# A change to a kernel

A Trainium2 kernel in raw Bass. Each change is traced through the code before it is run; then its result is given, and at the end why.

## The inputs

From the reference program:

~~~python
D_MODEL = 1024
BATCH = 1
SEQ = 512
DEPTH = 2
DEC_BATCH = 8
DEC_SEQ = 4
PAST_LEN = 2048
PAGE_SIZE = 128
HEAD_DIM = 64
N_Q_HEADS = 12
N_KV_HEADS = 4
GQA_GROUP = N_Q_HEADS // N_KV_HEADS
WINDOW = 128
Q_BLOCK = WINDOW
ROPE_THETA = 10000.0
CONV_CH = N_Q_HEADS * HEAD_DIM
CONV_W = 3
N_MEM = 256
N_X_HEADS = 4
X_DIM = N_X_HEADS * HEAD_DIM
D_FF = 4 * D_MODEL
N_MIXERS = 2
N_ATT_LAYERS = (DEPTH + 1) // 2
N_CONV_LAYERS = DEPTH // 2
ATT_IN = N_Q_HEADS * HEAD_DIM + 2 * N_KV_HEADS * HEAD_DIM + X_DIM
CONV_IN = 3 * CONV_CH + X_DIM
MIX_OUT = CONV_CH + X_DIM
EPS = 1e-6
NEG = -1e30
kernel_name = "hybrid_swa_sink_shortconv_memxattn_step"
_drawn_inputs = setup_inputs
def setup_inputs(seed: int = 0) -> dict:
    key = jax.random.key(seed)
    ks = jax.random.split(key, 24)
    f32 = jnp.float32
    def nrm(k, shape, scale=1.0):
        return jax.random.normal(k, shape, f32) * scale
    def gain(k, shape):
        return 1.0 + 0.05 * jax.random.normal(k, shape, f32)
    return {
        "x_prompt": nrm(ks[0], (BATCH, SEQ, D_MODEL)),
        "x_sample": nrm(ks[1], (DEC_BATCH, DEC_SEQ, D_MODEL)),
        "mem_prompt": nrm(ks[2], (BATCH, N_MEM, D_MODEL)),
        "cache_swa_k": nrm(ks[3], (N_ATT_LAYERS, DEC_BATCH, WINDOW, N_KV_HEADS, HEAD_DIM)),
        "cache_swa_v": nrm(ks[4], (N_ATT_LAYERS, DEC_BATCH, WINDOW, N_KV_HEADS, HEAD_DIM)),
        "state_conv": nrm(ks[5], (N_CONV_LAYERS, DEC_BATCH, CONV_W - 1, CONV_CH)),
        "cache_mem_k": nrm(ks[6], (DEPTH, DEC_BATCH, N_MEM, N_X_HEADS, HEAD_DIM)),
        "cache_mem_v": nrm(ks[7], (DEPTH, DEC_BATCH, N_MEM, N_X_HEADS, HEAD_DIM)),
        "norm_mix": gain(ks[8], (DEPTH, D_MODEL)),
        "w_in_att": nrm(ks[9], (N_ATT_LAYERS, D_MODEL, ATT_IN), D_MODEL ** -0.5),
        "q_norm_att": gain(ks[10], (N_ATT_LAYERS, HEAD_DIM)),
        "k_norm_att": gain(ks[11], (N_ATT_LAYERS, HEAD_DIM)),
        "sinks": nrm(ks[12], (N_ATT_LAYERS, N_Q_HEADS), 0.5),
        "w_in_conv": nrm(ks[13], (N_CONV_LAYERS, D_MODEL, CONV_IN), D_MODEL ** -0.5),
        "conv_w": nrm(ks[14], (N_CONV_LAYERS, CONV_W, CONV_CH), CONV_W ** -0.5),
        "norm_mem": gain(ks[15], (DEPTH, D_MODEL)),
        "w_mem_kv": nrm(ks[16], (DEPTH, D_MODEL, 2 * X_DIM), D_MODEL ** -0.5),
        "q_norm_x": gain(ks[17], (DEPTH, HEAD_DIM)),
        "k_norm_x": gain(ks[18], (DEPTH, HEAD_DIM)),
        "w_out": nrm(ks[19], (DEPTH, MIX_OUT, D_MODEL), MIX_OUT ** -0.5),
        "norm_mlp": gain(ks[20], (DEPTH, D_MODEL)),
        "w_up": nrm(ks[21], (DEPTH, D_MODEL, D_FF), D_MODEL ** -0.5),
        "w_down": nrm(ks[22], (DEPTH, D_FF, D_MODEL), D_FF ** -0.5),
    }
def setup_inputs(seed=0):
    import zlib
    import numpy as np
    out = dict(_drawn_inputs(seed))
    spreads = {}
    factors = {'q_norm_att': 5.609, 'sinks': 8.0, 'q_norm_x': 8.0}
    for name, (base, spread) in spreads.items():
        noise = np.random.default_rng([zlib.crc32(name.encode()), seed]).standard_normal(out[name].shape)
        drawn = base * np.exp(spread * noise) if base else spread * noise
        out[name] = __import__('jax').numpy.asarray(drawn.astype(out[name].dtype))
    for name, factor in factors.items():
        out[name] = (out[name] * factor).astype(out[name].dtype)
    return out
~~~

## The kernel

This version passes the check below. Parts that the changes do not touch are left out, as marked.

~~~python
from contextlib import ExitStack
import numpy as np
import concourse.bass as bass
from concourse import mybir
D = 1024
SEQ = 512
SB, ST = 8, 4
NS = SB * ST
NT = SEQ + NS
HALF = NT // 2
KC = D // 128
NMEM = 256
HD = 64
NQH, NKV, NXH = 12, 4, 4
# ... lines 15 to 19 left out
QROW = 32
# ... lines 21 to 24 left out
DUO = 256
Q_MEM, Q_ATT, Q_OUT0 = 0, 2, 5
# ... lines 27 to 46 left out
def build_kernel(nc, xT, memT, wst, cst, rope, swakT, swav, xkT, xv, yT, o_kp, o_vp, o_cp, o_mk, o_mv,
                 o_ks, o_vs, o_vn, o_cs):
# ... lines 49 to 58 left out
    X, _ = place("x_res", [128, KC, NT])
# ... lines 60 to 71 left out
    sconv, _ = place("sconv", [128, CONVC, SB, ST + 2], at=at_s)
    oconv, _ = place("oconv", [128, CONVC, NT], at=at_s + CONVC * SB * (ST + 2) * 4)
    qpad1, _ = place("qpad1", [128, 2, SB, QROW], at=at_s + CONVC * (SB * (ST + 2) + NT) * 4)
    Zs = [z0, z1]
    NORM_TO = [0, 1, 1, 0]
    stage, _ = place("w_stage", [128, 2, KC, DUO])
    w_hi, at_whi = place("w_hi", [128, 2, KC, DUO], f32r)
    w_lo, at_wlo = place("w_lo", [128, 2, KC, DUO], f32r)
# ... lines 80 to 84 left out
    msq, at_msq = place("msq", [128, KC, NMEM])
# ... lines 86 to 95 left out
    one, _ = place("one", [128, 1])
    eps_t, _ = place("eps_t", [128, 1])
    nsink, _ = place("nsink", [128, 16])
    memk, _ = place("memk", [128, 2, 2, NMEM])
    memv, _ = place("memv", [128, 2, 2, NXH * HD])
# ... lines 101 to 106 left out
    vb, at_vb = place("vb", [128, SB, NKV * HD])
# ... lines 108 to 117 left out
    mst, _ = place("mst", [128, 4])
# ... lines 119 to 121 left out
    with ExitStack() as ctx:
        def sem(name):
            return ctx.enter_context(nc.semaphore(name))
        zps = [ctx.enter_context(nc.psum_tensor(f"zps{i}", [128, 2, 512], f32)) for i in range(2)]
        tps = ctx.enter_context(nc.psum_tensor("tps", [128, 2, 512], f32))
        ops = ctx.enter_context(nc.psum_tensor("ops", [128, 2, 512], f32))
        w_in = [sem(f"w_in{d}") for d in range(2)]
        w_his = [sem(f"w_his{d}") for d in range(2)]
        w_his_part, w_los_part, w_his_half, w_los_half = (sem(s) for s in ("w_his_part", "w_los_part", "w_his_half", "w_los_half"))
        zeroed, one_rdy = sem("zeroed"), sem("one_rdy")
        w_los = [sem(f"w_los{d}") for d in range(2)]
        z_full = [sem(f"z_full{s}") for s in range(2)]
        z_free = [sem(f"z_free{s}") for s in range(2)]
# ... lines 135 to 141 stand in the diff
        n_sq, n_ms, n_inv, n_inv2, n_dev, n_out = (sem("n_" + s) for s in ("sq", "ms", "inv", "inv2", "dev", "out"))
        r_sw, r_out, r_last = [sem(f"r_sw{i}") for i in range(2)], sem("r_out"), sem("r_last")
        v_t, v_out = sem("v_t"), sem("v_out")
        ch = sem("dve_chain")
        u_sq, u_hi, u_lo = sem("u_sq"), sem("u_hi"), sem("u_lo")
        w_sum12, w_sum34, w_sum1, w_sum2 = sem("w_sum12"), sem("w_sum34"), sem("w_sum1"), sem("w_sum2")
        w_hi_a11, w_hi_s12, w_hi_s34 = (sem("w_hi_" + s) for s in ("a11", "s12", "s34"))
        w_lo_a11, w_lo_s12, w_lo_s34 = (sem("w_lo_" + s) for s in ("a11", "s12", "s34"))
        x_raw, x_his, x_los = sem("x_raw"), sem("x_his"), sem("x_los")
        x_sq, x_add = sem("x_sq"), sem("x_add")
        prod = {i: sem(f"prod_{i}") for i in (1, 2, 5, 6, 7)}
        t1_out, u2_out, u5_out = sem("t1_out"), sem("u2_out"), sem("u5_out")
        c11_out, c12_out, c22_out, h2_out, u_relu = (sem(s) for s in ("c11_out", "c12_out", "c22_out", "h2_out", "u_relu"))
        y_mul, u_sq2 = sem("y_mul"), sem("u_sq2")
        g_s, g_max, g_exp, g_r, g_p, g_pv, g_t, g_pt, g_o, g_ohi, g_olo = (
            sem("g_" + s) for s in ("s", "max", "exp", "r", "p", "pv", "t", "pt", "o", "ohi", "olo"))
        qp_rdy, kt_new = sem("qp_rdy"), sem("kt_new")
        c_o, c_tail, c_read, c_hi, c_lo = (sem("c_" + s) for s in ("o", "tail", "read", "hi", "lo"))
        b_out, kp_out, win_out, vn_out, stored = (sem(s) for s in ("b_out", "kp_out", "win_out", "vn_out", "stored"))
        z_half, y_half = sem("z_half"), sem("y_half")
        y_out, st_rdy = sem("y_out"), sem("st_rdy")
# ... lines 163 to 178 left out
        def taken(eng, q, p):
            eng.wait_ge(z_free[p % 2], q * 2 + (p // 2 + 1))
# ... lines 181 to 194 left out
        def w_block(d, row, col):
            return stage[:, d].rearrange("p (a b) n -> p a b n", b=2)[:, :, col, row * 128:(row + 1) * 128]
# ... lines 197 to 225 left out
        def key_raw(tb):
            return tmp[:, 4, tb * 256:(tb + 1) * 256]
        def key_sq(tb):
            return tmp[:, tb, 0:256]
        def key_normed(tb):
            return tmp[:, 5, tb * 256:(tb + 1) * 256]
# ... lines 232 to 254 left out
        def score_cols(j, p, hf):
# ... lines 256 to 258 left out
            if j >= G_L1:
                return tps[:, hf, p * 256:p * 256 + w]
# ... lines 261 to 301 left out
        def product_parts(n):
# ... lines 303 to 311 left out
            for h in heads.get(kind, []):
                c, r = h // 2, 64 * (h % 2)
                if kind == "ss":
                    rows = ops[r:r + 64, 1, c * 256:(c + 1) * 256].rearrange("p (b k t) -> p k b t", b=SB, t=ST)
                    parts.append((lambda A, of, r=r, c=c: A[r:r + 64, c * GRP:(c + 1) * GRP, SEQ:NT].rearrange(
                        "p g (b t) -> p g b t", b=SB), rows[:, h % 2 * GRP:(h % 2 + 1) * GRP]))
                else:
                    rows = ops[r:r + 64, a, c * 256:(c + 1) * 256].rearrange("p (b k t) -> p b k t", b=SB, t=ST)
# ... lines 320 to 333 left out
        def _(sp):
            for i in range(4):
                c = slice(2 * i, 2 * i + 2)
                sp.dma_start(memx[:, c, :], memT[:, c, :]).then_inc(ld[f"mem{i}"], 16)
                sp.dma_start(stage[:, 0, c], wst[0, :, c]).then_inc(ld[f"w{i}"] if i < 3 else w_in[0], 16)
            for h in range(2):
                c = slice(4 * h, 4 * h + 4)
                sp.dma_start(stage[:, 1, c], wst[1, :, c]).then_inc(w_in[1] if h else ld["w3"], 16)
            def swapped(r):
                sp.wait_ge(n_out, r + 1)
                if r >= 2:
                    sp.wait_ge(r_out, r - 1)
                for to in range(0, 128, 32):
                    sp.dma_start(tmp[to:to + 32, 4 + r % 2, :], z0[to ^ 32:(to ^ 32) + 32, r, :]).then_inc(r_sw[r % 2], 16)
            def weight(q, d):
                sp.wait_ge(w_los[d], q)
                sp.dma_start(stage[:, d], wst[2 * q + d]).then_inc(w_in[d], 16)
            def weights(q0, q1):
                with sp.Fori(q0, q1) as q:
                    for d in range(2):
                        sp.wait_ge(w_los[d], q)
                        sp.dma_start(stage[:, d].rearrange("p k n -> p (k n)"),
# ... lines 356 to 371 stand in the diff
            swapped(3)
            swapped(4)
            weight(Q_OUT0, 0)
            swapped(5)
# ... lines 376 to 381 stand in the diff
            sp.dma_start(o_ks, kt[:, :, :, ST:132]).then_inc(win_out, 16)
            sp.wait_ge(v_out, 2)
            sp.dma_start(o_vn, vn[0:NS, :]).then_inc(vn_out, 16)
            sp.dma_start(o_vp, vp[:, 3, :]).then_inc(vn_out, 16)
            weights(Q_OUT0 + 1, QUADS)
        @block.tensor
        def _(pe):
            tfree, ofree = [None], [None]
            def take(cell):
                if cell[0] is not None:
                    pe.wait_ge(*cell[0])
            def panel(q, p, hi, lo, c0=0, c1=NT, ready=None, order=range(KC), between=None):
                d, slot, w = p // 2, p % 2, (p % 2) * 128
                if p % 2 == 0:
                    pe.wait_ge(w_los[d], q + 1)
# ... lines 397 to 399 left out
                for j, k in enumerate(order):
                    if ready is not None:
                        pe.wait_ge(*ready(j))
                    for i, (w_, r_) in enumerate(((w_hi, hi), (w_hi, lo), (w_lo, hi))):
                        for h in range(parts):
                            mm = pe.matmul(zps[slot][:, h, 0:n], w_[:, d, k, w:w + 128],
                                           r_[:, k, c0 + h * n:c0 + (h + 1) * n],
                                           start=(j == 0 and i == 0), stop=(j == KC - 1 and i == 2))
                    if j == KC - 1:
                        mm.then_inc(z_full[slot], 1)
                    if between is not None:
                        between(j, mm)
            def colsum(n, cols):
                if n in (3, 5):
                    pe.wait_ge(x_add, 7 * (n // 5 + 1))
                elif n == 2:
                    pe.wait_ge(x0_add, KC - 1)
# ... lines 417 to 421 left out
                for h in range(parts):
                    mm = pe.matmul(tps[:, h, 0:w], ones, pacc[:, h * w:(h + 1) * w], start=True, stop=True)
                mm.then_inc(s_full, 1)
                tfree[0] = (s_sd, n)
            def headsum(n):
                pe.wait_ge(n_sq, n + 1)
                take(tfree)
                for h in range(2):
                    mm = pe.matmul(tps[:, h, 0:HALF], headones, tmp[:, n % 2, h * HALF:(h + 1) * HALF], start=True, stop=True)
                mm.then_inc(n_ms, 1)
                tfree[0] = (n_dev, n + 1)
            def memory_products(l, p, k):
                d, tb = p // 2, p % 2
                c = l * NMEM + tb * 128
                for i, (w_, r_) in enumerate(((w_hi, 0), (w_hi, 1), (w_lo, 0))):
                    mm = pe.matmul(zps[tb][:, d, 0:256], act_hl[1][r_][:, k, c:c + 128], w_[:, d, k, :],
                                   start=(k == 0 and i == 0), stop=(k == KC - 1 and i == 2))
                if k == KC - 1:
                    mm.then_inc(z_full[tb], 1)
            def first_panels():
                for i in range(4):
# ... lines 443 to 445 left out
                    else:
                        pe.wait_ge(w_los[0], 1)
# ... lines 448 to 450 left out
            def memory_panel(l, p):
                d, tb, q = p // 2, p % 2, Q_MEM + l
                halved = (l, p) in ((0, 2), (1, 0))
                if halved:
                    pe.wait_ge(w_los_half, l + 1)
                elif p % 2 == 0:
                    pe.wait_ge(w_los[d], q + 1)
                if l == 1:
                    pe.wait_ge(z_free[tb], d + 1)
                for k in range(KC):
                    if halved and k == KC // 2:
                        pe.wait_ge(w_los[d], q + 1)
                    if (l, p) == (1, 0):
                        pe.wait_ge(m_los[l], k + 1)
# ... lines 465 to 475 stand in the diff
                tb = m % 2
                pe.wait_ge(k_n, m + 1)
                if m >= 2:
                    pe.wait_ge(mk_out, m - 1)
                for c in range(2):
                    mm = pe.transpose(ops[:, tb, c * 128:(c + 1) * 128], key_normed(tb)[:, c * 128:(c + 1) * 128], ident)
                mm.then_inc(k_t, 1)
                ofree[0] = (mk_out, m + 1)
            def turn_v(c):
                taken(pe, Q_ATT + 2, 2 + c)
                take(ofree)
                for t in range(4):
                    pe.transpose(ops[:, 0, t * 128:(t + 1) * 128], z0[:, 10 + c, t * 128:(t + 1) * 128], ident)
                pe.transpose(ops[0:NS, 1, 0:128], z0[:, 10 + c, SEQ:NT], ident).then_inc(v_t, 1)
                ofree[0] = (v_out, 1 + c)
            def score_pair(j, p):
# ... lines 492 to 496 left out
                if 0 <= n < 2:
                    taken(pe, Q_OUT0 - 1, 2 + n)
# ... lines 499 to 502 left out
                if kind == "swa":
# ... lines 504 to 506 left out
                    for hf in range(2):
                        r = slice(64 * hf, 64 * hf + 64)
                        mm = pe.matmul(score_cols(j, p, hf), z0[r, 2 + b * 3 + p, a * 128:(a + 1) * 128],
                                       z0[r, b, max(a - 1, 0) * 128:(a + 1) * 128], start=True, stop=True)
                if kind == "xp":
                    pe.wait_ge(n_out, N_QX[a] + 2)
                    pe.wait_ge(mk_out, 4)
                    for hf in range(2):
                        r, t = slice(64 * hf, 64 * hf + 64), b % 2 * 2 + p
                        mm = pe.matmul(score_cols(j, p, hf), Zs[a][r, (8 if a == 0 else 0) + b // 2, t * 128:(t + 1) * 128],
                                       memk[r, a, b // 2, :], start=True, stop=True)
                if kind == "ss":
                    pe.wait_ge(kt_new, 2)
                    pe.wait_ge(qp_rdy, 1)
                    for hf in range(2):
                        for i in range(4):
                            mm = pe.matmul(score_cols(j, p, hf)[32 * i:32 * i + 32, :], qs[:, p, 4 * hf + i, :],
                                           kt[:, p, 4 * hf + i, :], start=True, stop=True)
                if kind == "sx":
                    pe.wait_ge(qp_rdy, 2 + a)
                    for hb in range(2):
                        pe.wait_ge(ld[f"kx{hb}"], 16 * (a + 1))
                        for hp in range(2):
                            for i in range(4):
                                mm = pe.matmul(score_cols(j, p, hb)[32 * i:32 * i + 32, :], (qpad0, qpad1)[a][:, hp, 4 * hb + i, :],
                                               kxs[hb][:, hp, i, :], start=(hp == 0), stop=(hp == 1))
                mm.then_inc(g_s, 1)
                if j >= G_L1:
                    tfree[0] = (g_max, PAIR0[j] + p + 1)
            def turn_pair(j, p):
# ... lines 537 to 548 left out
                bank = tps[:, n % 2]
                for i in range(2):
                    u = 2 * p + i
                    for t in range(width(j) // 128):
                        mm = pe.transpose(bank[:, t * 256 + i * 128:t * 256 + (i + 1) * 128], sm[slot(j)][:, u, t * 128:(t + 1) * 128], ident)
                    if GR[j][0] == "ss":
                        mm = pe.transpose(bank[0:NS, 256 + i * 128:256 + (i + 1) * 128], sm[slot(j)][:, u, 160:192], ident)
                mm.then_inc(g_t, 1)
                tfree[0] = (g_pt, n + 1)
            def values(j):
# ... lines 559 to 575 left out
                for i, t in enumerate(tiles):
                    for hf in range(2):
                        h = 2 * hp + hf
                        v = vp[:, t, h * 64:(h + 1) * 64] if kind == "swa" else memv[:, a, t, h * 64:(h + 1) * 64]
                        mm = pe.matmul(ops[64 * hf:64 * hf + 64, hp, half * 256:half * 256 + n], v,
                                       pt[:, j % 2, i, hf * n:(hf + 1) * n], start=(i == 0), stop=(i == len(tiles) - 1))
                if kind == "swa" or half == 1:
                    mm.then_inc(g_o, 1)
# ... lines 584 to 587 left out
            def values_ss():
                pe.wait_ge(ld["vb"], 16)
                if prod_need[PRODUCT[P_SS]] is not None:
                    pe.wait_ge(*out_of_banks(prod_need[PRODUCT[P_SS]]))
                for hp in range(2):
                    for hb in range(2):
# ... lines 594 to 596 left out
                        for i in range(4):
                            at = c + QROW * i
                            mm = pe.matmul(ops[32 * i:32 * i + 32, 0, c:c + 128], pts[:, 0, at:at + QROW],
                                           vb[:, 4 * hb + i, hp * 128:(hp + 1) * 128], start=False, stop=True, skip_group_check=True)
                mm.then_inc(g_o, 1)
            def turn_sample_rows():
# ... lines 603 to 606 left out
                for hp in range(2):
                    for hb in range(2):
                        c = hp * 256 + hb * 128
                        mm = pe.transpose(ops[:, 1, c:c + 128], xrows[0][:, hp, hb * 128:(hb + 1) * 128], ident)
                mm.then_inc(g_o, 1)
            def values_sx(l):
# ... lines 613 to 617 left out
                for hb in range(2):
                    pe.wait_ge(ld[f"vx{hb}"], 16 * (l + 1))
                    for i in range(4):
                        s_ = 4 * hb + i
                        for t in range(2):
                            mm = pe.matmul(ops[32 * i:32 * i + 32, 1 - l, hb * 256:(hb + 1) * 256],
                                           probs[:, t, s_ * QROW:(s_ + 1) * QROW], vxs[hb][:, t, i, :], start=(t == 0), stop=(t == 1))
                mm.then_inc(g_o, 1)
            def turn_rows(l):
# ... lines 627 to 630 left out
                for hb in range(2):
                    for c in range(2):
                        mm = pe.transpose(ops[:, l, c * 256 + hb * 128:c * 256 + (hb + 1) * 128], xrows[l][:, hb, c * 128:(c + 1) * 128], ident)
                mm.then_inc(g_o, 1)
# ... lines 635 to 651 left out
            def panel_by_halves(q, p, hi, lo):
                d, slot, w = p // 2, p % 2, (p % 2) * 128
                pe.wait_ge(z_free[slot], q * 2 + p // 2)
                for h in range(2):
                    for k in range(KC):
                        for i, (w_, r_) in enumerate(((w_hi, hi), (w_hi, lo), (w_lo, hi))):
                            mm = pe.matmul(zps[slot][:, h, 0:HALF], w_[:, d, k, w:w + 128], r_[:, k, h * HALF:(h + 1) * HALF],
                                           start=(k == 0 and i == 0), stop=(k == KC - 1 and i == 2))
                    mm.then_inc((z_half, z_full[slot])[h], 1)
            def product(i, bank, l, begin, fresh, done, n=0):
                fw, fx = PRODUCTS[i]
                fw = fw[n % 2] if i == 1 else fw
                for a in range(KC // 2):
                    if fresh:
                        pe.wait_ge(x_los, 24 * l + 6 * a + X_STEP[i])
                    for j, (pw, px) in enumerate(((0, 0), (0, 1), (1, 0))):
                        mm = pe.matmul(bank, wf_hl[pw][:, fw, a, :], x_form(l, px, fx, a)[:, 0, :], start=(begin and a == 0 and j == 0),
                                       stop=(a == KC // 2 - 1 and j == 2), skip_group_check=True)
                mm.then_inc(done, 1)
# ... lines 671 to 688 left out
            def product_2(q, l, u, n, fresh, early):
                pe.wait_ge(w_los[n % 2], q + (n // 2 + 1))
# ... lines 691 to 721 left out
                if stat:
                    colsum(stat, NT)
                for m in range(8):
                    if m == 0:
                        pe.wait_ge(z_free[1], q * 2 + 3)
                    if m == 7:
                        panel_by_halves(q + (2 + m // 4), m % 4, *act_hl[l])
                    else:
                        panel(q + (2 + m // 4), m % 4, *act_hl[l], ready=(lambda k: (u_lo, u0 * 2 + (k + 1))) if m == 0 else None)
            def mlp(q0, l, stat):
                mlp_group(q0, l, 16 * l, early=l == 0, fresh=True, stat=stat)
                with nc.Fori(1, GROUPS, engines=[mybir.EngineType.PE], hint_back_edge=True) as g:
                    mlp_group(g * 4 + q0, l, g * 4 + 16 * l)
# ... lines 735 to 742 stand in the diff
            turn_keys(1)
            memory_panel(1, 3)
# ... lines 745 to 752 stand in the diff
                    for p in range(pairs(0)):
                        score_pair(0, p)
                if i == 11:
                    turn_v(0)
            attention_0()
            out_proj(Q_OUT0, 0, lambda k: (g_olo, O0_READY[k]), range(KC))
            mlp(Q_MLP0, 0, 3)
            def chunk_read(k, mm):
                if k < EARLY:
                    mm.then_inc(c_read, 1)
            for i in range(20):
                panel(Q_CONV + i // 4, i % 4, *act_hl[1], ready=normed(2) if i == 0 else None,
                      between=chunk_read if i == 19 else None)
# ... lines 766 to 784 left out
        def _(dve):
# ... lines 786 to 790 left out
            def split_lo(q, d):
                dve.wait_ge(w_his[d], q + 1)
                dve.tensor_tensor(w_lo[:, d], stage[:, d], w_hi[:, d].bitcast(f32), ALU.subtract).then_inc(w_los[d], 1)
# ... lines 794 to 796 left out
            def lo_s12(u):
                dve.wait_ge(w_hi_s12, u + 1)
                dve.tensor_tensor(w_form(1, W_S1, 2), wsum[:, 0:2], w_form(0, W_S1, 2).bitcast(f32), ALU.subtract).then_inc(w_lo_s12, 1)
            def sums(q, u, n):
# ... lines 801 to 805 left out
                dve.tensor_tensor(wsum[:, 0], w_block(d, 1, 0), w_block(d, 1, 1), ALU.add).then_inc(w_sum1, 1)
                dve.wait_ge(w_sum1, u + 1)
                dve.tensor_tensor(wsum[:, 1], wsum[:, 0], w_block(d, 0, 0), ALU.add).then_inc(w_sum12, 1)
                sums_34(u, n)
            def sums_34(u, n):
# ... lines 811 to 813 left out
                dve.tensor_tensor(wsum[:, 2], w_block(d, 0, 0), w_block(d, 1, 0), ALU.add)
                dve.wait_ge(w_sum12, u + 1)
                dve.tensor_tensor(wsum[:, 3], wsum[:, 1], w_block(d, 0, 1), ALU.add).then_inc(w_sum34, 1)
            def lo_s34(u):
                dve.wait_ge(w_hi_s34, u + 1)
                dve.tensor_tensor(w_form(1, W_S3, 2), wsum[:, 2:4], w_form(0, W_S3, 2).bitcast(f32), ALU.subtract).then_inc(w_lo_s34, 1)
            def lo_a11(u, n):
                dve.wait_ge(w_hi_a11, u + 1)
                dve.tensor_tensor(w_form(1, W_A11[n % 2])[:, 0], w_block(n % 2, 0, 0), w_form(0, W_A11[n % 2])[:, 0].bitcast(f32),
                                  ALU.subtract).then_inc(w_lo_a11, 1)
            def lo_a12_a22(q, n):
                d = n % 2
                dve.wait_ge(w_his[d], q + (n // 2 + 1))
                src = stage[:, d].rearrange("p (a b) (f n) -> p b f a n", b=2, f=2)[:, 1]
                dve.tensor_tensor(w_form(1, W_A12, 2), src, w_form(0, W_A12, 2).bitcast(f32), ALU.subtract).then_inc(w_los[d], 1)
# ... lines 829 to 835 left out
            def inv_rms(n, cols):
                dve.wait_ge(s_sd, n)
                dve.reciprocal(rstd[:, 0:cols], tmp[:, 2, 0:cols]).then_inc(s_rstd, 1)
                dve.wait_ge(s_rstd, n)
            def head_norm(n):
                kind, l, i = NORMS[n]
                dve.wait_ge(n_inv2, n + 1)
                taken(dve, *norm_panel(n))
                y0, y0_sq = tmp[:, 2, :], tmp[:, 3, :]
                dve.scalar_tensor_tensor(out=halves(y0_sq), in0=tps[:, :, 0:HALF], scalar=HD * EPS, in1=halves(y0_sq),
                                         op0=ALU.add, op1=ALU.mult).then_inc(n_dev, 1)
                dve.wait_ge(n_dev, n + 1)
                link(dve.scalar_tensor_tensor(out=y0_sq, in0=y0_sq, scalar=-3.0 * HD, in1=y0, op0=ALU.add, op1=ALU.mult))
# ... lines 849 to 854 left out
            def rotate_last():
# ... lines 856 to 859 left out
                dve.tensor_tensor(z, z, other, ALU.add).then_inc(r_last, 1)
            def key_sums(m):
                dve.wait_ge(k_sq, m + 1)
                dve.tensor_reduce(kst[:, m % 2, 0, :], by_head(key_sq(m % 2)), mybir.AxisListType.X, ALU.add).then_inc(k_ms, 1)
# ... lines 864 to 876 left out
            def norm_lo(n, k, norm):
                dve.wait_ge(a_his, 4 * n + k + 1)
                hi, lo = act_hl[NORM_TO[n]]
                dve.scalar_tensor_tensor(out=lo[:, k, :], in0=X[:, k, :], scalar=gain(norm, k),
                                         in1=hi[:, k, :].bitcast(f32), op0=ALU.mult, op1=ALU.subtract).then_inc(a_los, 1)
# ... lines 882 to 1009 left out
            def hidden_lo(l, u, m):
                dve.wait_ge(u_hi, u + 1)
                hi, lo = act_hl[l]
                dve.tensor_tensor(lo[:, m, :], tmp[:, 3 + m % 2, :], hi[:, m, :].bitcast(f32),
                                  ALU.subtract).then_inc(u_lo, 1)
            def take_c11(u, n):
                dve.wait_ge(t1_out, u + 1)
                dve.wait_ge(prod[2], u + 1)
                dve.tensor_tensor(half_tmp(0, 0), bank_a(n), t1_buf(n), ALU.add).then_inc(c11_out, 1)
            def take_c12(q, u, n):
                dve.wait_ge(u2_out, u + 1)
                dve.wait_ge(z_full[0], q * 2 + (n + 1))
                dve.tensor_tensor(half_tmp(0, 1), bank_c(n), u2_buf(n), ALU.add).then_inc(z_free[0], 1)
            def take_c22(u, n):
                dve.wait_ge(u5_out, u + 1)
                dve.wait_ge(prod[7], u + 1)
                dve.tensor_tensor(c22_buf, bank_b(n), u5_buf, ALU.add).then_inc(c22_out, 1)
# ... lines 1027 to 1032 left out
            def mean_square(n):
                dve.wait_ge(s_full, n)
                dve.tensor_scalar(halves(tmp[:, 0, :]), tps[:, :, 0:HALF], 1.0 / D, EPS, ALU.mult, ALU.add).then_inc(s_sd, 1)
                dve.wait_ge(s_sd, n)
                dve.reciprocal(rstd[:, :], tmp[:, 0, :]).then_inc(s_rstd, 1)
                dve.wait_ge(s_rstd, n)
            def last_residual(q, m, y0):
                p = m % 4
                for h in range(2):
# ... lines 1042 to 1048 left out
                    dve.tensor_tensor(X[:, m, c], tmp[:, 0, c], X[:, m, c], ALU.add).then_inc(y_half, 1)
            def mlp_group(q, l, u0, y0, stat=None, then=None, more=True, last=False):
# ... lines 1051 to 1083 left out
                for m in range(8):
# ... lines 1085 to 1098 left out
                    dve.tensor_tensor(X[:, m, :], tmp[:, 0, :], X[:, m, :], ALU.add).then_inc(z_free[p % 2], 1)
                    dve.wait_ge(z_free[p % 2], (q + (2 + m // 4)) * 2 + (p // 2 + 1))
                    if then:
                        norm_lo(then[0], m, then[1])
# ... lines 1103 to 1108 left out
            def memory_lo(l, k):
                cols = slice(l * NMEM, (l + 1) * NMEM)
                dve.wait_ge(m_hi, KC * l + k + 1)
                dve.scalar_tensor_tensor(out=act_hl[1][1][:, k, cols], in0=memx[:, k, :], scalar=gain(4 + l, k),
                                         in1=act_hl[1][0][:, k, cols].bitcast(f32), op0=ALU.mult,
                                         op1=ALU.subtract).then_inc(m_los[l], 1)
            dve.wait_ge(ld["con"], 16)
            for i in range(4):
                c = slice(2 * i, 2 * i + 2)
                dve.wait_ge(ld[f"mem{i}"], 16)
                for k in (2 * i, 2 * i + 1):
                    memory_lo(0, k)
                if i < 3:
                    dve.wait_ge(w_his_part, i + 1)
                else:
                    dve.wait_ge(w_his[0], 1)
                dve.tensor_tensor(w_lo[:, 0, c], stage[:, 0, c], w_hi[:, 0, c].bitcast(f32), ALU.subtract).then_inc(
                    w_los_part if i < 3 else w_los[0], 1)
            def split_lo_halves(q, d):
                for half, made, n, done in ((0, w_his_half, q + 1, w_los_half), (1, w_his[d], q + 1, w_los[d])):
# ... lines 1129 to 1150 stand in the diff
            for k in range(4, KC):
                norm_lo(0, k, 0)
# ... lines 1153 to 1158 stand in the diff
                key_norm(m)
# ... lines 1160 to 1167 stand in the diff
                if 0 < i < 10:
                    split_next(q, p)
                if i == 10:
                    for p in range(pairs(0)):
                        max_pair(0, p)
                if 1 <= i <= 10:
                    head_norm(i - 1)
            attention_0()
            dve.wait_ge(kp_out, 16)
            out_proj(Q_OUT0, 0, 2)
            mlp(Q_MLP0, 0, 3, (2, 1))
            def mixer_lo(n):
                c = O1_ORDER[n]
                dve.wait_ge(c_hi, n + 1)
                src = oconv[:, c, :] if c < 6 else ocross[:, c - 6, :]
                dve.tensor_tensor(act_hl[1][1][:, c, :], src, act_hl[1][0][:, c, :].bitcast(f32), ALU.subtract).then_inc(c_lo, 1)
            for i in range(20):
# ... lines 1185 to 1189 left out
                if i == 0:
                    inv_rms(4, NT)
                if i < 2:
                    take_scaled(q, p, z1[:, i, :])
                else:
# ... lines 1195 to 1198 left out
                    taken(dve, q, p)
                    if what == 1:
# ... lines 1201 to 1208 left out
                        link(dve.tensor_tensor(sconv[:, c, :, 2:ST + 2], by_b(tmp[:, 4, SEQ:NT]), by_b(tmp[:, 5, SEQ:NT]), ALU.mult))
# ... lines 1210 to 1212 left out
                        link(dve.tensor_scalar(ys, sconv[:, c, :, 0:ST], tap(0, c), None, ALU.mult))
                        for j in (1, 2):
                            dve.scalar_tensor_tensor(out=y, in0=v[:, j:SEQ + j], scalar=tap(j, c), in1=y,
                                                     op0=ALU.mult, op1=ALU.add)
                            link(dve.scalar_tensor_tensor(out=ys, in0=sconv[:, c, :, j:ST + j], scalar=tap(j, c), in1=ys,
                                                          op0=ALU.mult, op1=ALU.add))
# ... lines 1219 to 1235 left out
        def _(act):
            sd_free = [None]
            def copy(out, in_, **kw):
                return act.activation(out, in_, ACT.Copy, **kw)
            def split_hi(q, d, first=False):
                act.wait_ge(w_in[d], q * 16 + 16)
                if not first:
                    act.wait_ge(z_full[1], q * 2 + (d - 1))
                copy(w_hi[:, d], stage[:, d]).then_inc(w_his[d], 1)
            def split_next(q, p):
                if p % 2 == 0 and next_duo(q, p):
                    split_hi(*next_duo(q, p), first=isinstance(q, int) and next_duo(q, p)[0] == 0)
            def root(src, dst, mean_of, sem_in, n, sem_out, free):
                act.wait_ge(sem_in, n)
                if sd_free[0]:
                    act.wait_ge(*sd_free[0])
                act.activation(dst, src, ACT.Sqrt, bias=eps, scale=1.0 / mean_of).then_inc(sem_out, 1)
                sd_free[0] = free
            def root_tokens(n, cols):
                src, dst = tps[:, :, 0:HALF], halves(tmp[:, 2, :])
                root(src, dst, D, s_full, n, s_sd, (s_rstd, n))
            def root_heads(n):
                act.wait_ge(n_ms, n + 1)
                act.wait_ge(*sd_free[0])
                act.activation(halves(tmp[:, 2, :]), tps[:, :, 0:HALF], ACT.Abs_reciprocal_sqrt, bias=eps, scale=1.0 / HD).then_inc(n_inv, 1)
# ... lines 1261 to 1263 left out
            def square(n):
                taken(act, *norm_panel(n))
# ... lines 1266 to 1268 left out
            def norm_hi(n, k, norm):
                copy(act_hl[NORM_TO[n]][0][:, k, :], X[:, k, :], scale=gain(norm, k)).then_inc(a_his, 1)
# ... lines 1271 to 1426 left out
            def mlp_group(q, l, u0, early=False, stat=False, then=None, last=False, more=True):
                for n in range(4):
# ... lines 1429 to 1455 left out
                    else:
# ... lines 1457 to 1459 left out
                        copy(w_hi[:, 0], stage[:, 0]).then_inc(w_his[0], 1)
# ... lines 1461 to 1470 left out
                for m in range(8):
# ... lines 1472 to 1479 left out
                    if then is not None:
                        taken(act, q + 2 + m // 4, m % 4)
                        norm_hi(then[0], m, then[1])
                    if last and m < 7:
                        taken(act, q + 2 + m // 4, m % 4)
# ... lines 1485 to 1496 left out
            def memory_hi(l, k):
                copy(act_hl[1][0][:, k, l * NMEM:(l + 1) * NMEM], memx[:, k, :], scale=gain(4 + l, k)).then_inc(m_hi, 1)
            act.dma_start(con[:, 0:C_IDENT], cst[:, 0:C_IDENT]).then_inc(ld["con"], 16)
            def take_memory(l, p):
                tb, q = p % 2, Q_MEM + l
                full(act, q, p)
                act.wait_ge(s_rstd, 1)
                if p >= 2:
                    copy(memv[:, l, tb, :], zps[tb][:, p // 2, 0:256], scale=mst[:, 2 + tb:3 + tb]).then_inc(z_free[tb], 1)
                    return
                if l:
                    act.wait_ge(k_n, tb + 1)
                copy(key_raw(tb), zps[tb][:, p // 2, 0:256], scale=mst[:, 2 + tb:3 + tb]).then_inc(z_free[tb], 1)
            def square_key(l, p):
                if p < 2:
                    taken(act, Q_MEM + l, p)
# ... lines 1513 to 1516 left out
            def keys_out(m):
                l, tb = m // 2, m % 2
                act.wait_ge(k_t, m + 1)
                copy(memk[:, l, :, tb * 128:(tb + 1) * 128], ops[:, tb, 0:256].rearrange("p (c n) -> p c n", c=2),
                     scale=hgain(4 + l)).then_inc(mk_out, 1)
            def square_x0(k):
                if k >= 3:
                    act.wait_ge(x0_add, k - 2)
                act.activation((pacc if k == 0 else (psq, rstd)[k % 2])[:, :], X[:, k, :], ACT.Square).then_inc(x0_sq, 1)
            act.wait_ge(zeroed, 2)
            act.activation(tails[:, 0, :], tails[:, 0, :], ACT.Sqrt)
            act.wait_ge(ld["con"], 16)
            for i in range(4):
                c = slice(2 * i, 2 * i + 2)
                act.wait_ge(ld[f"mem{i}"], 16)
                for k in (2 * i, 2 * i + 1):
                    memory_hi(0, k)
                if i < 3:
                    act.wait_ge(ld[f"w{i}"], 16)
                else:
                    act.wait_ge(w_in[0], 16)
                copy(w_hi[:, 0, c], stage[:, 0, c]).then_inc(w_his_part if i < 3 else w_his[0], 1)
                for k in (2 * i, 2 * i + 1):
                    act.activation(msq[:, k, :], memx[:, k, :], ACT.Square).then_inc(m_sq, 1)
            act.wait_ge(ld["w3"], 16)
# ... lines 1542 to 1573 stand in the diff
            for k in range(3):
                square_x0(k)
            act.wait_ge(ld["x1"], 16)
            for k in range(4, KC):
                norm_hi(0, k, 0)
            take_memory(1, 3)
# ... lines 1580 to 1585 stand in the diff
            root_keys(3)
# ... lines 1587 to 1597 stand in the diff
                    root_heads(i - 1)
                if i == 10:
                    for p in range(pairs(0)):
                        exp_pair(0, p)
                if i == 11:
                    turned_v(0)
            attention_0()
            act.wait_ge(kp_out, 16)
            act.wait_ge(vn_out, 32)
            act.wait_ge(win_out, 32)
            out_proj(Q_OUT0, 0, 2)
            mlp(Q_MLP0, 0, (2, 1), False)
            def mixer_hi(n):
# ... lines 1611 to 1615 left out
                copy(act_hl[1][0][:, c, :], oconv[:, c, :] if c < 6 else ocross[:, c - 6, :]).then_inc(c_hi, 1)
            for i in range(20):
# ... lines 1618 to 1621 left out
                if i == 0:
                    root_tokens(4, NT)
# ... lines 1624 to 1647 left out
        def _(pool):
# ... lines 1649 to 1653 left out
            def sum_squares(n, src, cols, before):
                if n > 1:
                    pool.wait_ge(s_full, n - 1)
                for k in range(KC):
# ... lines 1658 to 1663 left out
                    ins = pool.tensor_tensor(pacc[:, 0:cols], pacc[:, 0:cols], psq[:, 0:cols], ALU.add)
# ... lines 1665 to 1674 left out
            def scale(j):
# ... lines 1676 to 1684 left out
                if kind == "ss":
                    link(ins)
                    for u in range(2 * pairs(j)):
                        own = sm[at][:, u, 128:132].unsqueeze(1).broadcast_to([128, SB, ST])
                        blk = con[:, C_BLK + u % 2 * SB:C_BLK + (u % 2 + 1) * SB].unsqueeze(2).broadcast_to([128, SB, ST])
# ... lines 1690 to 1693 left out
            pool.memset(one[:, :], 1.0).then_inc(one_rdy, 1)
# ... lines 1695 to 1698 left out
            pool.wait_ge(m_sq, KC)
            pool.dma_start(kt[:, :, :, 0:128], swakT).then_inc(ld["kt"], 16)
            pool.dma_start(vb[:, :, :], swav).then_inc(ld["vb"], 16)
            pool.wait_ge(ld["rope"], 16)
            for r in range(7):
# ... lines 1704 to 1707 left out
                pool.tensor_tensor(z, z, other, ALU.add).then_inc(r_out, 1)
# ... lines 1709 to 1711 left out
            pool.wait_ge(ld["kt"], 16)
# ... lines 1713 to 1858 left out
~~~

## The check

Each version is built for the chip and then run in the instruction-level simulator with its race detector on. The run must end, and the outputs must be finite and agree with the reference within bounds. A version can fail by a data race, a semaphore race, a deadlock, NaN or inf, wrong values, a read of memory that it has not written, or a refusal by the build. The simulator fills memory that was never written with NaN and refuses most reads of bytes that still belong to an earlier tile. The race detector takes semaphore waits and drains, with what follows from them, as order. Queue order serves between TensorE's matmuls and transposes, except in the row-tile case below; on another engine it does not order a compute instruction's write after an earlier compute instruction's read, whatever the distance. It also counts as data races, when nothing orders them, two engines on one PSUM bank and 32-partition quadrant, reads included; two matmuls from different row tiles of one tiling mode into one bank and quadrant; and two Pool instructions in which different Q7 cores both read or both write the same 16 partitions, the cores being counted from each operand's start partition. A wait on an engine's compute instruction covers its earlier compute instructions. Most reads of SBUF or PSUM bytes last written under another tensor's name are refused, padding included.

## Change 1, to the kernel above

~~~diff
--- before.py
+++ after.py
@@ -135,7 +135,7 @@
         ld = {n: sem("ld_" + n) for n in ("con", "con2", "mem0", "mem1", "mem2", "mem3", "w0", "w1", "w2", "w3", "x", "x1", "rope", "kt", "vb", "kx0", "kx1", "vx0", "vx1")}
         m_hi, m_sq, m_los = sem("m_hi"), sem("m_sq"), [sem(f"m_lo{l}") for l in range(2)]
         k_sq, k_ms, k_sd, k_r, k_n, k_t, mk_out = (sem(s) for s in ("k_sq", "k_ms", "k_sd", "k_r", "k_n", "k_t", "mk_out"))
-        x0_sq, x0_add = sem("x0_sq"), sem("x0_add")
+        m_sum, x0_sq, x0_add = sem("m_sum"), sem("x0_sq"), sem("x0_add")
         a_his, a_los = sem("a_his"), sem("a_los")
         sq_acc, pool_ch = sem("sq_acc"), sem("pool_chain")
         s_full, s_sd, s_rstd = sem("s_full"), sem("s_sd"), sem("s_rstd")
@@ -356,16 +356,9 @@
                                      wst.rearrange("a p k n -> (a p) (k n)")[bass.ds(q * 256 + d * 128, 128), :]
                                      ).then_inc(w_in[d], 16)
             weights(1, Q_ATT + 2)
-            for l in range(2):
-                sp.wait_ge(mk_out, 4)
-                sp.dma_start(o_mk[l].rearrange("(c f) d n -> (f d) c n", f=2), memk[:, l, :, :]).then_inc(stored, 16)
-                for p in (2, 3):
-                    taken(sp, Q_MEM + l, p)
-                sp.dma_start(o_mv[l], memv[:, l, :, :]).then_inc(stored, 16)
-            sp.wait_ge(ld["vb"], 16)
-            sp.dma_start(o_vs.rearrange("b s d -> s b d"), vb[ST:128, :, :]).then_inc(win_out, 16)
             swapped(0)
             weight(Q_ATT + 2, 0)
+            sp.wait_ge(k_t, 4)
             swapped(1)
             swapped(2)
             weight(Q_ATT + 2, 1)
@@ -376,6 +369,14 @@
             swapped(6)
             swapped(7)
             weight(Q_OUT0, 1)
+            for l in range(2):
+                sp.wait_ge(mk_out, 4)
+                sp.dma_start(o_mk[l].rearrange("(c f) d n -> (f d) c n", f=2), memk[:, l, :, :]).then_inc(stored, 16)
+                for p in (2, 3):
+                    taken(sp, Q_MEM + l, p)
+                sp.dma_start(o_mv[l], memv[:, l, :, :]).then_inc(stored, 16)
+            sp.wait_ge(ld["vb"], 16)
+            sp.dma_start(o_vs.rearrange("b s d -> s b d"), vb[ST:128, :, :]).then_inc(win_out, 16)
             sp.wait_ge(r_out, 2)
             sp.dma_start(o_kp, z0[:, 0:2, SEQ - 128:SEQ]).then_inc(kp_out, 16)
             sp.wait_ge(kt_new, 2)
@@ -465,11 +466,9 @@
                     memory_products(l, p, k)
             def memory_sums():
                 pe.wait_ge(one_rdy, 1)
-                pe.wait_ge(m_sq, KC)
+                pe.wait_ge(m_sum, 3)
                 for tb in range(2):
-                    for k in range(KC):
-                        mm = pe.matmul(tps[:, tb, 0:1], msq[:, k, tb * 128:(tb + 1) * 128], one[:, :],
-                                       start=(k == 0), stop=(k == KC - 1))
+                    mm = pe.matmul(tps[:, tb, 0:1], msq[:, 0, tb * 128:(tb + 1) * 128], one[:, :], start=True, stop=True)
                 mm.then_inc(s_full, 1)
                 tfree[0] = (s_sd, 1)
             def turn_keys(m):
@@ -735,8 +734,9 @@
             def normed(n):
                 return lambda k: (a_los, 4 * n + k + 1)
             first_panels()
+            memory_panel(0, 2)
             memory_sums()
-            for l, p in ((0, 2), (0, 3), (1, 0), (1, 1), (1, 2)):
+            for l, p in ((0, 3), (1, 0), (1, 1), (1, 2)):
                 memory_panel(l, p)
             pe.wait_ge(ld["con2"], 16)
             turn_keys(0)
@@ -745,8 +745,9 @@
             for i in range(12):
                 panel(Q_ATT + i // 4, i % 4, *act_hl[0], ready=normed(0) if i == 0 else None,
                       between=(lambda k, mm: colsum(2, NT) if k == 1 else None) if i == 1 else None)
-                if i in (2, 3):
-                    turn_keys(i)
+                if i == 2:
+                    turn_keys(2)
+                    turn_keys(3)
                 if 1 <= i <= 10:
                     headsum(i - 1)
                 if i == 10:
@@ -1129,22 +1130,35 @@
                     c = slice(half * 4, half * 4 + 4)
                     dve.wait_ge(made, n)
                     dve.tensor_tensor(w_lo[:, d, c], stage[:, d, c], w_hi[:, d, c].bitcast(f32), ALU.subtract).then_inc(done, 1)
+            def memory_sum(i, n):
+                if i:
+                    dve.wait_ge(m_sum, i)
+                else:
+                    dve.wait_ge(m_sq, KC)
+                dve.tensor_tensor(msq[:, 0:n, :], msq[:, 0:n, :], msq[:, n:2 * n, :], ALU.add).then_inc(m_sum, 1)
+            memory_sum(0, 4)
             split_lo_halves(0, 1)
+            memory_sum(1, 2)
+            memory_sum(2, 1)
             link(dve.tensor_scalar(hgain_n[:, :], con[:, C_HG:C_HG + 4], -0.5 / HD, None, ALU.mult))
             link(dve.tensor_scalar(nsink[:, :], con[:, C_SINK:C_SINK + 16], -1.0, None, ALU.mult))
-            for k in range(KC):
+            for k in range(4):
                 memory_lo(1, k)
+            dve.wait_ge(w_his_half, 2)
+            dve.tensor_tensor(w_lo[:, 0, 0:4], stage[:, 0, 0:4], w_hi[:, 0, 0:4].bitcast(f32), ALU.subtract).then_inc(w_los_half, 1)
             dve.wait_ge(s_sd, 1)
             dve.reciprocal(mst[:, 2:4], mst[:, 0:2]).then_inc(s_rstd, 1)
-            split_lo_halves(1, 0)
-            norm_lo(0, 0, 0)
+            dve.wait_ge(w_his[0], 2)
+            dve.tensor_tensor(w_lo[:, 0, 4:8], stage[:, 0, 4:8], w_hi[:, 0, 4:8].bitcast(f32), ALU.subtract).then_inc(w_los[0], 1)
+            for k in range(4, KC):
+                memory_lo(1, k)
             for m in range(2):
                 key_sums(m)
             split_lo(1, 1)
-            for k in range(1, 4):
-                norm_lo(0, k, 0)
             for m in range(2):
                 key_norm(m)
+            for k in range(4):
+                norm_lo(0, k, 0)
             split_lo(2, 0)
             for k in (1, 2):
                 add_x0(k)
@@ -1153,6 +1167,7 @@
             for k in range(3, KC):
                 add_x0(k)
             split_lo(2, 1)
+            inv_rms(2, NT)
             for m in (2, 3):
                 key_sums(m)
             for m in (2, 3):
@@ -1160,8 +1175,6 @@
             dve.wait_ge(ld["con2"], 16)
             for i in range(12):
                 q, p = Q_ATT + i // 4, i % 4
-                if i == 0:
-                    inv_rms(2, NT)
                 if i == 11:
                     rotate_last()
                 take_scaled(q, p, z0[:, i, :])
@@ -1542,32 +1555,33 @@
             copy(w_hi[:, 1, 0:4], stage[:, 1, 0:4]).then_inc(w_his_half, 1)
             act.wait_ge(w_in[1], 16)
             copy(w_hi[:, 1, 4:8], stage[:, 1, 4:8]).then_inc(w_his[1], 1)
+            for k in range(4):
+                memory_hi(1, k)
             act.dma_start(X[:, 0:4, :], xT[:, 0:4, :]).then_inc(ld["x"], 16)
-            for k in range(KC):
+            for k in range(4, KC):
                 memory_hi(1, k)
-            root(tps[:, :, 0:1], mst[:, 0:2].unsqueeze(2), D, s_full, 1, s_sd, (s_rstd, 1))
             act.wait_ge(w_in[0], 32)
             act.wait_ge(z_full[1], 1)
             copy(w_hi[:, 0, 0:4], stage[:, 0, 0:4]).then_inc(w_his_half, 1)
             act.dma_start(con[:, C_IDENT:C_N], cst[:, C_IDENT:C_N]).then_inc(ld["con2"], 16)
             act.dma_start(X[:, 4:8, :], xT[:, 4:8, :]).then_inc(ld["x1"], 16)
+            root(tps[:, :, 0:1], mst[:, 0:2].unsqueeze(2), D, s_full, 1, s_sd, (s_rstd, 1))
+            copy(w_hi[:, 0, 4:8], stage[:, 0, 4:8]).then_inc(w_his[0], 1)
             take_memory(0, 0)
             take_memory(0, 1)
-            copy(w_hi[:, 0, 4:8], stage[:, 0, 4:8]).then_inc(w_his[0], 1)
             square_key(0, 0)
             square_key(0, 1)
-            act.wait_ge(ld["x"], 16)
-            norm_hi(0, 0, 0)
             split_hi(1, 1)
-            for k in range(1, 4):
-                norm_hi(0, k, 0)
             root_keys(0)
             root_keys(1)
             take_memory(0, 2)
             take_memory(0, 3)
+            act.wait_ge(ld["x"], 16)
+            for k in range(4):
+                norm_hi(0, k, 0)
+            split_hi(2, 0)
             take_memory(1, 0)
             square_key(1, 0)
-            split_hi(2, 0)
             take_memory(1, 1)
             square_key(1, 1)
             take_memory(1, 2)
@@ -1580,6 +1594,7 @@
             for k in range(3, KC):
                 square_x0(k)
             split_hi(2, 1)
+            root_tokens(2, NT)
             keys_out(0)
             keys_out(1)
             root_keys(2)
@@ -1587,11 +1602,11 @@
             for i in range(12):
                 if i:
                     split_next(Q_ATT + i // 4, i % 4)
-                if i in (2, 3):
-                    keys_out(i)
+                if i == 3:
+                    keys_out(2)
+                    keys_out(3)
                 if i == 0:
                     act.dma_start(cs[:, :, :], rope).then_inc(ld["rope"], 16)
-                    root_tokens(2, NT)
                 if i < 10:
                     square(i)
                 if 1 <= i <= 10:
~~~

### Trace

1. Hunks in order.
   - New semaphore `m_sum`.
   - SP: the stores of `memk`, `memv` and `vb` move behind `weight(Q_OUT0, 1)`; `sp.wait_ge(k_t, 4)` is added before `swapped(1)`.
   - PE `memory_sums`: waits `m_sum` 3 and runs one matmul per tps bank on `msq[:, 0]`.
   - PE: `memory_panel(0, 2)` precedes `memory_sums`; `turn_keys(2)` and `turn_keys(3)` both follow panel 2.
   - DVE: three `memory_sum` folds; split halves, `memory_lo(1, k)` and `norm_lo(0, k)` are reordered; `inv_rms(2, NT)` precedes `key_sums(2)`.
   - ACT: `memory_hi(1, k)` wraps the X DMA; `root` comes after the con2 and x1 DMAs; the `norm_hi` calls and `split_hi(2, 0)` move; `root_tokens(2)` precedes `keys_out(0)`; `keys_out(2)` and `keys_out(3)` sit at i=3.

2. The folds. `memory_sum(0, 4)` waits `m_sq` 8, so all eight ACT squares are written. It writes `msq[:, 0:4]` from 0:4 plus 4:8, and `m_sum` becomes 1. The second waits 1, adds 2:4 into 0:2, and gives 2. The third waits 2, adds slice 1 into slice 0, and gives 3. Output and in0 are identical ranges, and in1 is disjoint. All are fp32 SBUF operands, legal on VectorE. Each fold waits for the previous one, which is the semaphore wait the Trainium skill asks for in its VectorE page for a same-engine read-after-write. Slice 0 holds all eight squares, so one matmul against `one` equals the former eight accumulated.

3. Is the matmul legal and complete? Each bank gets `start=True, stop=True` into column 0, so the result overwrites. PE waits `m_sum` 3. `s_full` is incremented on the bank 1 matmul; matmuls complete in order. ACT `root` then reads both banks after `s_full` 1.

4. Does the startup deadlock? PE `memory_panel(0, 2)` waits `w_los_half` 1, then `w_los[1]` 1. DVE makes both in `split_lo_halves(0, 1)`, after only the first fold. That fold needs `m_sq` 8, and the split needs `w_his_half` 1 and `w_his[1]` 1, which ACT produces before `root`. The remaining folds follow, so `memory_sums` runs. On ACT, `z_full[1]` 1 comes from the first panels, then `root` waits `s_full` 1. DVE meanwhile needs `m_hi` 9 to 12 (done earlier) and `w_his_half` 2 (before `root`). It then waits `s_sd` 1 and sets `s_rstd` 1. ACT next copies `w_hi[:, 0, 4:8]`, and `take_memory(0, 0)` waits `s_rstd` 1. No cycle.

5. Is duo 0 overwritten while read? The `w_hi[:, 0]` copies follow `z_full[1]` 1, so panels (0,0) and (0,1) are finished. Panel (0,2) reads duo 1 and writes bank 1 of `zps[0]`, while `take_memory(0, 0)` reads bank 0: different banks. DVE's w_lo writes follow the w_hi increments, hence the same PE completion.

6. `memory_panel(1, 0)` waits `w_los_half` 2, `z_free[0]` 1, `m_los[1]` k+1, and at k=4 `w_los[0]` 2. DVE supplies chunks 0..3, the halves, then chunks 4..7; none waits on this panel. Closed.

7. `split_hi(1, 1)` waits `z_full[1]` ≥ 2, from panel (0,3), which needs only the sums and duo 1. `split_hi(2, 0)` now precedes `take_memory(1, 0)` and waits `z_full[1]` ≥ 2·2−1 = 3, from panel (1,1). That needs `z_free[1]` 1, from `take_memory(0, 1)`, already issued. Its `w_in[0]` 48 is the SP load at q=2, d=0, which waits `w_los[0]` 2 and follows q=1's loads. The next SP load needs `w_los[1]` 2, from `split_lo(1, 1)`, which DVE reaches before the norms. `take_memory(1, 0)` waits `k_n` 1; `key_norm(0)` now comes ahead of `norm_lo(0, 0)`. No cycle.

8. `a_his` still counts chunks 0..3 then 4..7 in order, and `norm_lo(0, k)` waits k+1. ACT waits `ld["x"]` before chunk 0 and `ld["x1"]` before chunk 4. The con2 and x1 DMAs now leave before `s_full`; could they overwrite msq? `x_res` and `msq` are separate `place` calls with no printed overlay. The placement of con is left out.

9. Early `root_tokens(2)`: it waits `s_full` 2, which is `colsum(2)` inside panel i=1 at k=1. Before that PE needs `k_n` 1 and 2, `z_free` from takes (1,2) and (1,3), `w_los[0]` 3, `a_los` 8 and `x0_add` 7. ACT issues `square_x0(3..7)` and take (1,3) earlier. DVE issues `split_lo(2, 0)`, all eight norms and `add_x0` up to 7 earlier. `turn_keys(0)` and `turn_keys(1)` have no `mk_out` wait. So `s_full` 2 arrives without `keys_out(0)`. DVE `inv_rms(2)` waits `s_sd` 2, writes rstd, and only then does `key_sums(2)`; ACT reaches `root_keys(2)` afterward.

10. Could inv_rms overwrite rstd while `add_x0` reads it? `s_sd` 2 follows `colsum(2)`, which follows `x0_add` 7. `tmp[:, 2]` is rewritten by `root_heads(0)`, which waits `sd_free`; printed key buffers are tmp rows 0, 1, 4 and 5. Part of `key_norm` is left out, so its scratch is not visible.

11. Key transposes. `turn_keys(2)` waits `k_n` 3 and `mk_out` 1, writing ops bank 0; `turn_keys(3)` waits `k_n` 4 and `mk_out` 2, writing bank 1. `keys_out(0)` and `keys_out(1)` precede the ACT loop. At i=3 ACT waits `k_t` 3 and 4, both raised after panel 2. `headsum(1)` follows them and needs nothing from `keys_out(2)`. Later `score_pair(0, 0)` takes `(mk_out, 4)`.

12. SP moved past the `mk_out` 4 wait. `swapped(0)` writes `tmp[:, 4]`, home of `key_raw`; `n_out` 1 follows `head_norm(0)`, behind `key_norm(3)` on DVE. `swapped(1)` writes `tmp[:, 5]`, home of `key_normed`, still read by PE. The removed ordering is replaced by `sp.wait_ge(k_t, 4)`, attached to the last transpose of `turn_keys(3)`. PE reaches it before `headsum(1)`, so `n_out` 2 cannot be blocked.

13. Moved stores still wait `mk_out` 4, the four `z_free` counts and `ld["vb"]`. `win_out` keeps its two increments in the same order; ACT waits 32 after attention. An earlier consumer would be in left-out lines; `values_ss` still needs vb during attention.

14. The riskiest new access is the DMA into `tmp[:, 5]` beside the transposes of `key_normed`, closed by `sp.wait_ge(k_t, 4)`. The next is the in-place fold, closed by `m_sum`. No printed line leaves a race or a cycle, so a pass is forecast; what remains is the unseen overlays.

Verdict before the run: it passes the check (chance of passing: 88 in 100).

### Result

The version passed the check. It also gave the right result on a Trainium2 chip.

## Why change 1 passed

A near version failed with a data race:

~~~text
RaceCondition: Single-core race (core 0)
WRITE(tmp_74) without proper synchronization with prior op READ(tmp_74) which is PE instruction #399, but this WRITE is only synchronized with PE instructions through #350. The current op is SDMA packets on HWDGE queue of SP (qSPDynamicHW) engines 0,1,2,3,4,5,6,7,8,9,10,11,12,13,14,15 (#21 on engine 0).
Prior Instruction I-696 :  PE Matmult wait:S[mk_out]>=2 out=[dt.float32@ops_set+512:[[1024, 128], [1, 128]]] in=[dt.float32@con_78_set+88:[[974, 128], [1, 128]], dt.float32@tmp_74_set+2976:[[3264, 128], [1, 128]]] start_tensor_calc=True stop_tensor_calc=True is_transpose=True tile_size=(128, 128) tile_position=(0, 0) 
[cut]
~~~

From that version to this one:

~~~diff
--- before.py
+++ after.py
@@ -359,4 +359,5 @@
             swapped(0)
             weight(Q_ATT + 2, 0)
+            sp.wait_ge(k_t, 4)
             swapped(1)
             swapped(2)
@@ -745,6 +746,7 @@
                 panel(Q_ATT + i // 4, i % 4, *act_hl[0], ready=normed(0) if i == 0 else None,
                       between=(lambda k, mm: colsum(2, NT) if k == 1 else None) if i == 1 else None)
-                if i in (2, 3):
-                    turn_keys(i)
+                if i == 2:
+                    turn_keys(2)
+                    turn_keys(3)
                 if 1 <= i <= 10:
                     headsum(i - 1)
@@ -1601,6 +1603,7 @@
                 if i:
                     split_next(Q_ATT + i // 4, i % 4)
-                if i in (2, 3):
-                    keys_out(i)
+                if i == 3:
+                    keys_out(2)
+                    keys_out(3)
                 if i == 0:
                     act.dma_start(cs[:, :, :], rope).then_inc(ld["rope"], 16)
~~~

The easiest place to break was `tmp[:, 5]`. `swapped(1)` writes it by DMA (`tmp[to:to + 32, 4 + r % 2, :]` with r = 1), while the key transposes read it as `key_normed`. The base version ran `sp.wait_ge(mk_out, 4)` before `swapped(0)`. The change moves that wait with the stores to behind `weight(Q_OUT0, 1)`.

The near version shows the result of that move. Its message names a PE transpose waiting `S[mk_out]>=2`, which is `turn_keys(3)`. The offset 2976 in rows of 544 (pitch 3264 / 6) is 5·544 + 256, the first block of `key_normed(1)`. The write comes from the SP queue, so it is likely `swapped(1)`. There `turn_keys(3)` stood at i = 3, after `headsum(1)` at i = 2. `n_out` 2 therefore ordered the write only behind earlier PE work (#350 against read #399).

This version adds `sp.wait_ge(k_t, 4)`, and `k_t` 4 is raised by the last transpose of `turn_keys(3)`. It also issues both key turns before `headsum(1)`, so `n_out` 2 comes after them too. Either order alone is not run. The deciding rule is the check's: a DMA's write after a compute instruction's read of the same bytes is a race when no semaphore wait or drain, with what follows from them, orders the two, and a wait on an engine's compute instruction covers its earlier compute instructions.

The new folds of `msq` are ordered by `m_sq` 8, then `m_sum` 1, 2 and 3.

The trace in hindsight. The forecast was right. Step 12 decided it: it named the removed `mk_out` wait, the reader of `tmp[:, 5]` and the new `k_t` 4 wait. Its order of `turn_keys(3)` before `headsum(1)` is the second protection. Step 11's waits (`k_n` 3 with `mk_out` 1, `k_n` 4 with `mk_out` 2) recount correctly, as does step 7's `z_full[1]` 3. 

Steps 8, 10 and 13 rested partly on left-out lines: the placement of `con`, the scratch of `key_norm`, and consumers of `win_out`. The simulator pass settles those for the checker. The correct chip result agrees but does not by itself prove the absence of a race.

To carry over. When DMA stores are moved later on a queue, list the waits that move with them and check which later writes on that queue relied on those waits. Here a store's `mk_out` wait also guarded the reuse of `tmp[:, 5]`.
